# A change to a kernel

A Trainium2 kernel in raw Bass. Each change is traced through the code before it is run; then its result is given, and at the end why.

## The inputs

From the reference program:

~~~python
D_MODEL = 2048
BATCH = 1
SEQ = 256
DEPTH = 2
HG_WIDTH = D_MODEL // 4
MLA_WIDTH = D_MODEL // 2
RW_WIDTH = D_MODEL // 4
MIX_WIDTH = HG_WIDTH + MLA_WIDTH + RW_WIDTH
HG_HEAD_DIM = 128
HG_HEADS = HG_WIDTH // HG_HEAD_DIM
HG_CHUNK = 64
MLA_NOPE = 128
MLA_ROPE = 64
MLA_V = 128
MLA_HEADS = MLA_WIDTH // MLA_V
MLA_Q_RANK = 512
MLA_KV_RANK = 256
MLA_QK_DIM = MLA_NOPE + MLA_ROPE
ROPE_THETA = 10000.0
Q_BLOCK = 128
MASK_VALUE = -1e30
RW_HEAD = 64
RW_HEADS = RW_WIDTH // RW_HEAD
RW_W_RANK = 64
RW_A_RANK = 64
RW_V_RANK = 32
RW_G_RANK = 128
RW_GN_EPS = 64e-5
RW_SIZES = (RW_WIDTH, RW_WIDTH, RW_WIDTH, RW_W_RANK, RW_A_RANK, RW_G_RANK)
RW_IN = sum(RW_SIZES)
IN_SIZES = (HG_WIDTH, HG_WIDTH, HG_WIDTH, HG_WIDTH, MLA_Q_RANK, MLA_KV_RANK, MLA_ROPE, RW_IN)
IN_WIDTH = sum(IN_SIZES)
D_FF = ((8 * D_MODEL + 3 * 256 - 1) // (3 * 256)) * 256
RMS_EPS = 1e-6
kernel_name = "hymba_style_hgrn2_mla_rwkv7_hybrid"
~~~

The reference program's inputs, by name, type and shape:

~~~text
x: float32 [1, 256, 2048]
positions: int32 [1, 256]
attn_norm: float32 [2, 2048]
w_in: float32 [2, 2048, 4672]
hg_lower_bounds: float32 [2, 512]
hg_out_norm: float32 [2, 128]
mla_q_a_norm: float32 [2, 512]
mla_w_qb: float32 [2, 512, 1536]
mla_kv_a_norm: float32 [2, 256]
mla_w_kvb: float32 [2, 256, 2048]
mla_q_norm: float32 [2, 192]
mla_k_norm: float32 [2, 192]
rw_mu: float32 [2, 1792]
rw_w0: float32 [2, 512]
rw_w2: float32 [2, 64, 512]
rw_a0: float32 [2, 512]
rw_a2: float32 [2, 64, 512]
rw_g2: float32 [2, 128, 512]
rw_v0: float32 [1, 512]
rw_v1: float32 [1, 512, 32]
rw_v2: float32 [1, 32, 512]
rw_k_k: float32 [2, 512]
rw_k_a: float32 [2, 512]
rw_r_k: float32 [2, 8, 64]
rw_ln_w: float32 [2, 512]
rw_ln_b: float32 [2, 512]
w_o: float32 [2, 2048, 2048]
ffn_norm: float32 [2, 2048]
w_gate_up: float32 [2, 2048, 11264]
w_down: float32 [2, 5632, 2048]
~~~

## The kernel

This version passes the check below. Parts that the changes do not touch are left out, as marked.

~~~python
from contextlib import ExitStack
import numpy as np
import concourse.bass as bass
from concourse import mybir
F32 = mybir.dt.float32
F32R = mybir.dt.float32r
U32 = mybir.dt.uint32
I32 = mybir.dt.int32
ALU = mybir.AluOpType
ACT = mybir.ActivationFunctionType
AX = mybir.AxisListType
P = 128
D = 2048
SEQ = 256
# ... lines 15 to 77 left out
def build(nc, stream, x_in, positions, params, consts, lora, gains, rows, out):
    with ExitStack() as ctx:
# ... lines 80 to 99 left out
            hT_hi = sb("hT_hi", [P, KT, SEQ], F32R, on)
# ... lines 101 to 108 left out
        arena = sb("arena", [P, ARENA])
# ... lines 110 to 168 left out
        rw_r, rw_k, rw_v = pm[:, 0:4, :], pm[:, 4:8, :], pm[:, 8:12, :]
# ... lines 170 to 175 left out
        rw_e_r, rw_e_kk, rw_e_b = at(2048, 4, SEQ), rw_w, rw_b
        rw_factor = rw_e_r
# ... lines 178 to 229 left out
        def S(name):
            if name not in names:
                names[name] = sem(name)
            return names[name]
# ... lines 234 to 338 left out
        def _(pool):
            tt = nc.gpsimd.tensor_tensor
            steps = [0]
            chain = S("pool_steps")
            def v(ins):
                steps[0] += 1
                ins.then_inc(chain, 1)
                pool.wait_ge(chain, steps[0])
            def u(ins):
                steps[0] += 1
                ins.then_inc(chain, 1)
            def settle():
                pool.wait_ge(chain, steps[0])
            pool.dma_start(con[:, 0:P], consts[:, 0:P]).then_inc(ident_in, 16)
            pool.wait_ge(raw_in[RAW_SLOTS - 1], 16)
            pool.dma_start(con[:, P:N_CON], consts[:, P:N_CON]).then_inc(con_in, 16)
            pool.dma_start(par[:, :, :], params.rearrange("p (l n) -> p l n", l=DEPTH)).then_inc(par_in, 16)
            pool.dma_start(small[:, 200:202].bitcast(I32), positions).then_inc(pos_in, 16)
            for l in range(DEPTH):
                if l:
                    pool.wait_ge(S("hg_gate_ready"), l)
                    pool.wait_ge(S("rw_mix_lo"), l)
                pool.dma_start(row[:, 0:192], rows[l:l + 1, 0:192].broadcast_to([P, 192])).then_inc(row_in, 16)
                pool.dma_start(row[:, 192:256], rows[l:l + 1, 640:704].broadcast_to([P, ROPE])).then_inc(row_in, 16)
                pool.dma_start(lor[:, :], lora[l, :, :]).then_inc(lora_in, 16)
                if l == 0:
                    pool.wait_ge(con_in, 16)
                    for part in FOURTH[1:]:
                        v(nc.gpsimd.tensor_copy(hg_masks[part, 0, 0:32], hg_masks[part, 0, part]))
                        v(nc.gpsimd.tensor_copy(hg_masks[part, 3:8, 0:32], hg_masks[part, 3:8, part]))
                    v(tt(lev_lo[:, :, 0:HB], lev_lo[:, :, 0:HB], lev_lo[:, :, HB:RC], ALU.add))
                    v(nc.gpsimd.tensor_copy(in_upper, C("strict_up")[:, 32:33]))
                    for low in LOWER:
                        v(nc.gpsimd.memset(C("strict_lo")[low, 0:HB], 0.0))
                ro4 = ro.rearrange("p t (h d) -> p t h d", d=ROPE)
                qr4 = q_rope.rearrange("p t (h d) -> p t h d", d=ROPE)
                pool.wait_ge(row_in, 32 * (l + 1))
                pool.wait_ge(S("cs_ready"), 2)
                cos, sin = cs[:, 0, :, :], cs[:, 1, :, :]
                g1, g2 = over(row[:, 128:160], TT, 32), over(row[:, 160:192], TT, 32)
                u(tt(rope_tab[:, 0, :, :], g1, cos, ALU.mult))
                u(tt(rope_tab[:, 1, :, :], g2, sin, ALU.mult))
                u(tt(rope_tab[:, 2, :, :], g2, cos, ALU.mult))
                u(tt(rope_tab[:, 3, :, :], g1, sin, ALU.mult))
                pool.wait_ge(S("mla_in_normed"), l + 1)
                pool.wait_ge(S("hg_o_mm"), l + 1)
                pool.wait_ge(S("blocks_turned"), early_move_at(l, 2))
                v(tt(k_gained, k_rope, over(row[:, 192:256], TT, ROPE), ALU.mult))
                x1, x2 = k_gained[:, :, 0:32], k_gained[:, :, 32:64]
                k1, k2 = ro4[:, :, 8, 0:32], ro4[:, :, 8, 32:64]
                u(tt(k1, x1, cos, ALU.mult))
                u(tt(k_turned, x2, sin, ALU.mult))
                u(tt(k2, x2, cos, ALU.mult))
                settle()
                v(tt(k1, k1, k_turned, ALU.subtract))
                v(tt(k_turned, x1, sin, ALU.mult))
# ... lines 395 to 400 stand in the diff
                x1, x2 = qr4[:, :, :, 0:32], qr4[:, :, :, 32:64]
                o1, o2 = ro4[:, :, 0:8, 0:32], ro4[:, :, 0:8, 32:64]
                u(tt(o1, x1, tab(0), ALU.mult))
                u(tt(q_turned, x2, tab(1), ALU.mult))
                u(tt(o2, x2, tab(2), ALU.mult))
                settle()
                v(tt(o1, o1, q_turned, ALU.subtract))
# ... lines 408 to 413 stand in the diff
                ins.then_inc(s, 1)
                act.wait_ge(s, value)
            def half_hi(g4, s4, j, hf, w=CH):
                q = 2 * j + hf
                act.wait_ge(raw_in[j % 4], g4 * 16 + 16 * (j // 4 + 1))
                act.wait_ge(half_used, s4 * 8 + (q + 1))
                nc.scalar.activation(w_hi[:, q % HALF_RING, 0:2 * w], raw[:, j % 4, hf * 2 * w:(hf + 1) * 2 * w],
                                     ACT.Copy).then_inc(hi_done, 1)
            def split_hi(g4, s4, j, w=CH):
                half_hi(g4, s4, j, 0, w)
                half_hi(g4, s4, j, 1, w)
            def tables():
                for k in range(2):
                    act.wait_ge(S("angle_ready"), k + 1)
                    nc.scalar.activation(cs[:, k, :, :], small[:, 64 * k + 8:64 * k + 72].rearrange(
                        "p (t n) -> p t n", t=TT), ACT.Sin).then_inc(S("cs_ready"), 1)
                act.wait_ge(S("lb_shifted"), 1)
                nc.scalar.activation(small[:, 144:152], small[:, 144:152], ACT.Exp).then_inc(S("lb_exp"), 1)
            def x_hi(n, c):
                if by_dma(n, c):
                    act.wait_ge(S("moved"), 16 * x_move_at(n, c))
                    m4 = moved.rearrange("p (b k t e) -> p k t b e", b=4, k=4, t=TT)
                    for k in range(4):
                        g = n * KT + 4 * c + k
                        last = nc.scalar.activation(hT_hi[:, 4 * c + k, :].rearrange("p (t b e) -> p t b e", t=TT, b=4),
                                                    m4[:, k], ACT.Copy, scale=gain_col[:, g:g + 1])
                    last.then_inc(S("hT_hi_ready"), 1)
                    return
                act.wait_ge(S("x_turned"), turned_at(n, c))
                if n == c == 0:
                    act.wait_ge(S("gain_col_ready"), 1)
                for k in range(4):
                    last = nc.scalar.activation(hT_hi[:, 4 * c + k, :], bank(x_turn_bank(n, c), 2)[:, k * SEQ:(k + 1) * SEQ],
                                                ACT.Copy, scale=gain_col[:, n * KT + 4 * c + k:n * KT + 4 * c + k + 1])
                last.then_inc(S("hT_hi_ready"), 1)
            def x_squares(n, c):
                if n:
                    act.wait_ge(S("x_added"), added(n, c))
                    if n > 1:
                        act.wait_ge(S("act_row_ready"), sum(PAIRS) * (n // 2))
                    act.wait_ge(S("x_squares"), 8 * n + 2 * c)
                for t in range(TT):
                    if n == 0:
                        act.wait_ge(x_in_sem[c], 16)
                        if c:
                            act.wait_ge(S("x_squares"), 2 * c + t - 1)
                    nc.scalar.activation(silu[:, t, :], x[:, t, c * CH:(c + 1) * CH], ACT.Square,
                                         accum_out=small[:, 208 + 4 * t + c:209 + 4 * t + c]).then_inc(
                                             S("x_squares"), 1)
            def x_std(n):
                act.wait_ge(S("x_var"), n + 1)
                nc.scalar.activation(small[:, 218:220], small[:, 216:218], ACT.Sqrt).then_inc(S("x_std"), 1)
            def norm_tail(n, j):
                if j == 3:
                    x_hi(n, 3)
# ... lines 469 to 474 left out
            for l in range(DEPTH):
# ... lines 476 to 626 left out
                def mix_out(hf):
                    act.wait_ge(S("rw_ab_done"), ev)
                    act.wait_ge(S("mla_o_mm"), 2 * l + hf + 1)
                    nc.scalar.activation(hT_hi[:, 4 + 4 * hf:8 + 4 * hf, :], bank(4 + 2 * hf, 2).rearrange(
                        "p (h t) -> p h t", h=4), ACT.Copy).then_inc(S("mla_mix_hi"), 1)
# ... lines 632 to 640 left out
                def gt_out(k):
                    last = k == len(RW_LEVELS) - 1
                    for hf in range(2):
                        h8 = slice(8 * hf, 8 * hf + 8)
                        act.wait_ge(S("rw_gt_mm"), 10 * l + 2 * k + hf + 1)
                        g3 = bank(hf)[:, 0:8 * HB].rearrange("p (n t) -> p n t", n=8)
                        if last:
                            nc.scalar.activation(g_t[UPPER[0], h8, :], g3[UPPER[0]], ACT.Copy)
                            nc.scalar.activation(g_t[UPPER[1], h8, :], g3[UPPER[1]], ACT.Copy).then_inc(
                                S("rw_gt_ready"), 1)
                        else:
                            nc.scalar.activation(g_t[:, h8, :], g3, ACT.Copy).then_inc(S("rw_gt_ready"), 1)
# ... lines 653 to 661 left out
                nc.scalar.activation(pm[:, 13, :], pm[:, 13, :], ACT.Sigmoid).then_inc(S("rw_lora_in"), 1)
                nc.scalar.activation(pm[0:64, 12, :], pm[0:64, 12, :], ACT.Tanh).then_inc(S("rw_lora_in"), 1)
                for j in range(4):
                    nc.scalar.activation(rw_tmp[:, j, :], rw_k[:, j, :], ACT.Square,
                                         scale=par_of(l, "k_k")[:, j:j + 1]).then_inc(S("rw_kk_squares"), 1)
                up_out(1)
                for j in range(4):
                    nc.scalar.activation(rkb[:, j, :], C("ones2"), ACT.Copy, scale=par_of(l, "r_k")[:, j:j + 1]).then_inc(
                        S("rkb_ready"), 1)
                act.wait_ge(S("rw_lora_mm"), 2 * l + 1)
                for j in range(4):
                    nc.scalar.activation(rw_w[:, j, :], bank(0, 2)[:, j * SEQ:(j + 1) * SEQ], ACT.Sigmoid,
                                         bias=par_of(l, "w0")[:, j:j + 1]).then_inc(S("rw_w_ready"), 1)
                act.wait_ge(S("rw_lora_mm"), 2 * l + 2)
                for j in range(4):
                    nc.scalar.activation(rw_a[:, j, :], bank(2, 2)[:, j * SEQ:(j + 1) * SEQ], ACT.Sigmoid,
                                         bias=par_of(l, "a0")[:, j:j + 1]).then_inc(S("rw_a_ready"), 1)
                up_out(2)
                act.wait_ge(S("rw_a_ready"), 4 * ev)
                for j in range(4):
                    nc.scalar.activation(rw_factor[:, j, :], rw_a[:, j, :], ACT.Identity, bias=derived[:, l, 8 + j:9 + j],
                                         scale=par_of(l, "k_a")[:, j:j + 1]).then_inc(S("rw_factor"), 1)
                if l == 0:
                    nc.scalar.activation(v_first[:, :, :], rw_v, ACT.Copy)
                else:
                    act.wait_ge(S("rw_v1_mm"), l)
                    nc.scalar.activation(rw_bonus[0:32, 0, :], bank(2)[0:32, 0:SEQ], ACT.Copy).then_inc(S("rw_v1_ready"), 1)
                act.wait_ge(S("rw_kk_mm"), 2 * l + 1)
                nc.scalar.activation(srw[:, 128:144], bank(0)[:, 0:16], ACT.Sqrt).then_inc(S("rw_kk_norm"), 1)
                q_out(0)
                up_out(3)
                q_std()
                if l:
                    act.wait_ge(S("rw_v2_mm"), l)
                    for j in range(4):
                        nc.scalar.activation(rw_bonus[:, j, :], bank(2, 2)[:, j * SEQ:(j + 1) * SEQ], ACT.Sigmoid,
                                             bias=par_of(l, "v0")[:, j:j + 1]).then_inc(S("rw_vmix_ready"), 1)
                up_out(4)
                act.wait_ge(S("rw_exponent"), ev)
                act.wait_ge(S("rw_rk"), ev)
                nc.scalar.activation(rw_e_r, rw_b, ACT.Exp, scale=-C0).then_inc(S("rw_exp"), 1)
                nc.scalar.activation(rw_e_kk, rw_w, ACT.Exp, scale=-C0).then_inc(S("rw_exp"), 1)
                act.wait_ge(S("rw_exp"), 3 * l + 2)
                nc.scalar.activation(rw_e_b, rw_b, ACT.Exp, scale=C0).then_inc(S("rw_exp"), 1)
                nc.scalar.activation(srw[:, 48:64], srw[:, 32:48], ACT.Exp, scale=-C0).then_inc(S("rw_half_decay"), 1)
                q_out(1)
                stacked(0, v_st, 0)
                up_out(5)
                k_std(0)
                up_out(6)
                up_out(7)
                k_out(0)
                k_std(1)
                act.wait_ge(S("mla_r_turned"), 2 * l + 1)
                nc.scalar.activation(rT.rearrange("p h t -> p (h t)"), bank(6, 2), ACT.Copy).then_inc(S("mla_rT_ready"), 1)
# ... lines 717 to 724 stand in the diff
                softmax(2)
                probs_out(0)
                probs_out(1)
# ... lines 728 to 735 stand in the diff
                half_hi(g4 + (N_IN + N_PLAIN) // 4, s4 + N_IN // 4, 0, 1)
                gt_out(4)
                inverse_out()
                stacked(2, k_st, 4)
                for c in range(NC):
                    act.wait_ge(S("rw_sa_mm"), NC * l + c + 1)
                    nc.scalar.activation(sa.rearrange("p a b -> p (a b)"), bank(1)[:, 0:256], ACT.Copy).then_inc(
                        S("rw_sa_ready"), 1)
                    if c < 2:
                        half_hi(g4 + (N_IN + N_PLAIN) // 4, s4 + N_IN // 4, 1, c)
                s4o, g4o = s4 + N_IN // 4, g4 + (N_IN + N_PLAIN) // 4
                act.wait_ge(S("rw_y_centred"), ev)
                nc.scalar.activation(ysq, yc, ACT.Square).then_inc(S("rw_y_squares"), 1)
                act.wait_ge(S("rw_y_var"), ev)
                nc.scalar.activation(srw[:, 112:128], srw[:, 96:112], ACT.Sqrt).then_inc(S("rw_y_std"), 1)
                for n in range(2, N_O):
                    if n == 4:
                        act.wait_ge(S("rw_y_turned"), ev)
                        turned = bank(4, 2).rearrange("p (k i h t) -> p k i h t", k=NC, i=2, h=2)
                        placed = y_out.rearrange("p (i q) (k t) -> p q k i t", q=2, k=NC)
                        halves = (EVEN, ODD)
                        for h in range(2):
                            for q in range(2):
                                last = nc.scalar.activation(placed[halves[h], q, :, :, :], turned[halves[q], :, :, h, :], ACT.Copy)
                        last.then_inc(S("rw_y_placed"), 1)
                    split_hi(g4o, s4o, n)
                    if n == 4:
                        act.wait_ge(S("rw_out"), ev)
                        nc.scalar.activation(hT_hi[:, 12:16, :], y_out, ACT.Copy).then_inc(S("rw_mix_hi"), 1)
                    for i, k in enumerate(MIX_KEPT):
                        if n == min(4 + i, 6):
                            k4 = slice(4 * k, 4 * k + 4)
                            nc.scalar.activation(act_hi[:, k4, :], hT_hi[:, k4, :].bitcast(F32), ACT.Copy).then_inc(
                                S("mix_hi_kept"), 1)
                    if n == 7:
                        act.wait_ge(S("mix_hi_kept"), 4 * ev)
                    if n in X_HI_AT:
                        x_hi(2 * l + 1, X_HI_AT.index(n))
                        x_squares(2 * l + 1, X_HI_AT.index(n))
                g4f, s4f = g4o + N_O // 4, s4o + N_O // 4
                pair0 = sum(PAIRS) * l
                norm_of_ffn = 2 * l + 1
                for part, pairs in enumerate(PAIRS):
                    fresh = part == 0
                    makes_norm = part == len(PAIRS) - 1 and l < DEPTH - 1
                    def pair(i, first):
                        gi, si = i * 2 + g4f, i * 2 + s4f
                        for j in range(8):
                            if j == 6:
                                act.wait_ge(half_used, chunk_ends(si, 4))
                                if not (first and pair0 == 0):
                                    act.wait_ge(S("act_row_ready"), i + pair0)
                                act.wait_ge(S("rstd_ready"), norm_of_ffn + 1)
                                nc.scalar.activation(silu[:, 0, :], psum[:, 0, :], ACT.Silu, scale=rstd[:, 0:1])
                                nc.scalar.activation(silu[:, 1, :], psum[:, 1, :], ACT.Silu, scale=rstd[:, 1:2]).then_inc(
# ... lines 791 to 816 left out
        def _(dve):
            steps = [0]
            chain = sem("dve_steps")
            def v(ins):
                steps[0] += 1
                ins.then_inc(chain, 1)
                dve.wait_ge(chain, steps[0])
# ... lines 824 to 828 left out
            def vs(ins, name, value):
                ins.then_inc(S(name), 1)
                dve.wait_ge(S(name), value)
            tt, ts, stt = nc.vector.tensor_tensor, nc.vector.tensor_scalar, nc.vector.scalar_tensor_tensor
            red, rec, cp = nc.vector.tensor_reduce, nc.vector.reciprocal, nc.vector.tensor_copy
            ADD, SUB, MUL, MAX = ALU.add, ALU.subtract, ALU.mult, ALU.max
# ... lines 835 to 842 left out
            def row_blocks(src, n_move):
# ... lines 844 to 846 left out
                vs(last, "blocks_turned", n_move)
# ... lines 848 to 869 left out
            def norm_tail(n, j):
                if j == 3:
                    x_lo(n, 3)
                if j == 4:
                    dve.wait_ge(S("x_squares"), 8 * (n + 1))
                    v(red(small[:, 222:224], small[:, 208:216].rearrange("p (t c) -> p t c", t=TT), AX.X, ADD))
                    vs(ts(small[:, 216:218], small[:, 222:224], 1.0 / D, EPS, MUL, ADD), "x_var", n + 1)
                if j == 5:
                    dve.wait_ge(S("x_std"), n + 1)
                    vs(rec(rstd, small[:, 218:220]), "rstd_ready", n + 1)
            def add_x(s, j, c, n_added):
# ... lines 881 to 883 left out
                vs(tt(xs, xs, psum[:, b0:b0 + 2, :], ADD), "x_added", n_added)
                dve.sem_inc(acc_free[b0 // 2], 1)
            def tables():
# ... lines 887 to 902 left out
                vs(ts(co, co, -1.0, float(np.pi / 2), MUL, ADD), "angle_ready", 1)
# ... lines 904 to 908 left out
                vs(tt(small[:, 148:152], lb1, small[:, 136:140], SUB), "lb_shifted", 1)
# ... lines 910 to 922 left out
            for l in range(DEPTH):
# ... lines 924 to 942 left out
                def exponent(k):
# ... lines 944 to 951 left out
                    vs(tt(e[:, :, 1, :], b[:, :, 1, :], r, SUB), "hg_exponent", 8 * l + k + 1)
                def factors(k):
# ... lines 954 to 964 left out
                    vs(tt(e[:, :, 1, :], e[:, :, 1, :], qq[:, :, 1, :], MUL), "hg_factors", 7 * l + k)
# ... lines 966 to 992 left out
                def shift_rows(n, f0):
                    dve.wait_ge(S("rw_scaled"), 4 * l + n)
                    z = pm[:, f0:f0 + 4, 1:SEQ]
                    vs(tt(z, z, shifted[:, :, 0:SEQ - 1], ADD), "rw_shifted", 4 * l + n)
                flat = "p h t -> p (h t)"
                for j in range(N_IN):
# ... lines 999 to 1016 left out
                    if j == HG_GATES:
# ... lines 1018 to 1021 left out
                        vs(ts(hg_sig[:, :, :], hg_sig[:, :, :], TINY, None, MAX), "hg_sig_floor", ev)
# ... lines 1023 to 1059 left out
                    if j == HG_SQUARES:
                        dve.wait_ge(S("hg_squares"), ev)
                        v(red(small[:, 176:184], hg_sq.rearrange("p h (d n) -> p (h d) n", n=P), AX.X, ADD))
                        vs(ts(small[:, 184:192], small[:, 176:184], 1.0 / P, EPS, MUL, ADD), "hg_var", ev)
                    if j == HG_NORMED:
# ... lines 1065 to 1068 left out
                        vs(tt(hg_o, hg_o, hg_gate, MUL), "hg_o_ready", ev)
# ... lines 1070 to 1088 left out
                    if j == HG_TURN_O + 1:
                        dve.wait_ge(S("hg_mix_hi"), ev)
                        vs(tt(hT_lo[:, 0:4, :], bank(4, 2).rearrange("p (h t) -> p h t", h=4), hT_hi[:, 0:4, :].bitcast(F32),
# ... lines 1092 to 1118 left out
                def k_sums(hf):
                    dve.wait_ge(S("mla_k_squares"), 4 * l + 2 * hf + 2)
                    vs(red(small[:, 64 + 8 * hf:72 + 8 * hf], k_sq[:, hf, :, :], AX.X, ADD), "mla_k_sums", 2 * l + hf + 1)
# ... lines 1122 to 1131 left out
                def score_add(p):
                    h2, b0 = slice(2 * p, 2 * p + 2), 4 + 2 * (p % 2)
                    dve.wait_ge(S("mla_s_mm"), 8 * l + 2 * p + 2)
                    vs(tt(scores[:, h2, :], psum[:, b0:b0 + 2, 0:384], over(C("attn"), 2, 384), ADD),
# ... lines 1136 to 1142 left out
                        z = small[:, 32 + off + 2 * p:34 + off + 2 * p]
                        u(stt(z, z, -1.0, small[:, 80 + off + 2 * p:82 + off + 2 * p], MUL, MUL))
                    settle()
                    dve.sem_inc(S("mla_max"), 1)
                def probs(p):
                    h2 = slice(2 * p, 2 * p + 2)
                    dve.wait_ge(S("mla_exp"), 16 * l + 4 * p + 4)
                    for off, cols, n in parts:
                        u(rec(small[:, 64 + off + 2 * p:66 + off + 2 * p], small[:, 48 + off + 2 * p:50 + off + 2 * p]))
                    settle()
                    for h in range(2 * p, 2 * p + 2):
                        for off, cols, n in parts:
                            z = scores[:, h, cols]
                            u(ts(z, z, small[:, 64 + off + h:65 + off + h], None, MUL))
                    settle()
                    dve.sem_inc(S("mla_probs"), 1)
                def mix_lo(hf):
                    k4 = slice(4 + 4 * hf, 8 + 4 * hf)
                    dve.wait_ge(S("mla_mix_hi"), 2 * l + hf + 1)
                    vs(tt(hT_lo[:, k4, :], bank(4 + 2 * hf, 2).rearrange("p (h t) -> p h t", h=4), hT_hi[:, k4, :].bitcast(F32),
                          SUB), "mla_mix_lo", 2 * l + hf + 1)
                shift(4, 12, 2, 0)
                dve.wait_ge(S("rw_w_ready"), 4 * ev)
                v(nc.vector.tensor_tensor_scan(rw_b.rearrange(flat), C("reset"), rw_w.rearrange(flat), 0.0, MUL, ADD))
                b3 = rw_b.rearrange("p j (c i) -> p (j c) i", i=RC)
                v(ts(srw[:, 32:48], b3[:, :, RC - 1], 0.5, None, MUL))
                v(tt(b3, b3, along(srw[:, 32:48], RC), SUB))
                v(tt(rw_w, rw_b, rw_w, SUB))
                dve.sem_inc(S("rw_exponent"), 1)
                q_sums(0, 6)
                dve.wait_ge(S("rw_kk_norm"), ev)
                v(ts(srw[:, 128:144], srw[:, 128:144], 1e-12, None, MAX))
                v(rec(srw[:, 144:160], srw[:, 128:144]))
                v(cp(rw_inv.rearrange("p n (h i) -> p n h i", i=64), srw[:, 144:160].rearrange(
                    "p (n h) -> p n h", h=2).unsqueeze(3).broadcast_to([P, 8, 2, 64])))
                dve.sem_inc(S("rw_kk_scale"), 1)
                if l:
                    dve.wait_ge(S("rw_v1_mm"), l)
                    v(tt(rw_v, rw_v, v_first[:, :, :], SUB))
                q_sums(6, 8)
                dve.wait_ge(S("rw_kk_mm"), 2 * ev)
                dve.wait_ge(S("mla_rope_done"), 2 * l + 1)
                for j in range(4):
                    u(stt(rw_kk[:, j, :], bank(0, 2)[:, j * SEQ:(j + 1) * SEQ], par_of(l, "k_k")[:, j:j + 1], rw_k[:, j, :],
                          MUL, MUL))
                settle()
                dve.sem_inc(S("rw_kk_normed"), 1)
                dve.wait_ge(S("rw_factor"), 4 * ev)
                v(tt(rw_k, rw_k, rw_factor, MUL))
                v(tt(rw_tmp, rw_r, rw_k, MUL))
                dve.sem_inc(S("rw_rk"), 1)
                if l:
                    dve.wait_ge(S("rw_vmix_ready"), 4 * l)
                    v(stt(rw_v, rw_bonus, 1.0, rw_v, SUB, MUL))
                    v(tt(rw_v, v_first[:, :, :], rw_v, SUB))
# ... lines 1198 to 1205 stand in the diff
                v(tt(rw_a, rw_a, rw_e_b, MUL))
                k_sums(0)
                dve.wait_ge(S("rw_bonus_mm"), ev)
                vs(tt(rw_bonus.rearrange(flat), bank(2, 2), rw_v.rearrange(flat), MUL), "rw_bonus_done", ev)
                k_norm(0)
                k_sums(1)
                dve.wait_ge(S("rw_half_decay"), ev)
                hd = srw[:, 48:64].rearrange("p (j c) -> p j c", j=4)
                md = srw[:, 64:80].rearrange("p (j c) -> p j c", j=4)
                v(tt(md[:, :, 0:3], hd[:, :, 0:3], hd[:, :, 1:4], MUL))
                def product(k, dst, b0, mask):
                    dve.wait_ge(S("rw_m_mm"), 4 * l + k)
                    vs(tt(dst, bank(b0, 2).rearrange("p (n t) -> p n t", n=JC), over(C(mask), JC, RC), MUL),
                       "rw_m_ready", 4 * l + k)
                def turn_blocks(dst, src):
                    return nc.vector.transpose(dst.rearrange("p n t -> p (n t)"), src.rearrange("p n t -> p (n t)"))
                def level(k):
                    last = k == len(RW_LEVELS) - 1
                    for hf in range(2):
                        h8 = slice(8 * hf, 8 * hf + 8)
                        dve.wait_ge(S("rw_dinv_mm"), 10 * l + 2 * k + hf + 1)
                        d3 = bank(2 + hf)[:, 0:8 * HB].rearrange("p (n t) -> p n t", n=8)
                        if not last:
                            vs(nc.vector.copy_predicated(inv[:, h8, :], over(lev_lo[:, k, 0:HB], 8, HB).bitcast(U32), d3),
                               "rw_x", 10 * l + 2 * k + hf + 3)
                            vs(turn_blocks(inv_d[:, h8, :], inv[:, h8, :]), "rw_xt", 13 * l + 2 * k + hf + 3)
                        else:
                            for up in UPPER:
                                u(cp(inv_t[up, h8, 32:64], d3[up]))
                            settle()
                            dve.sem_inc(S("rw_xt"), 1)
                v(tt(inv, over(idst[:, 0:32], JC, HB), over(idst[:, 32:64], JC, HB), ADD))
                dve.wait_ge(S("rw_m_mm"), 4 * l + 1)
                a3 = bank(2, 2).rearrange("p (n t) -> p n t", n=JC)
                v(nc.vector.copy_predicated(inv, over(C("pair_lo")[:, 0:32], JC, HB).bitcast(U32), a3[:, :, 0:32]))
                vs(nc.vector.copy_predicated(inv, over(C("pair_lo")[:, 32:64], JC, HB).bitcast(U32), a3[:, :, 32:64]),
                   "rw_x", 10 * l + 1)
                vs(turn_blocks(inv_d, inv), "rw_xt", 13 * l + 1)
                dve.sem_inc(S("rw_x"), 1)
                dve.sem_inc(S("rw_xt"), 1)
                for low in LOWER:
                    u(cp(a_low[low], a3[low, :, 0:HB]))
                settle()
                product(1, mab, 2, "strict_lo")
# ... lines 1250 to 1258 stand in the diff
                score_add(3)
                probs(1)
                level(1)
                probs(2)
# ... lines 1263 to 1269 stand in the diff
                product(2, mak_t, 4, "strict_up")
                product(3, mrk_t, 6, "incl_up")
                level(4)
                dve.wait_ge(S("rw_xt"), 13 * ev)
                for c in range(NC):
                    dve.wait_ge(S("rw_rhs_mm"), NC * l + c + 1)
                    vs(cp(rhs.rearrange("p a b -> p (a b)"), bank(0)[:, 0:256]), "rw_rhs_ready", NC * l + c + 1)
                    if c == 0:
                        product(4, mrb_t, 6, "incl_up")
                    half_lo(s4 + N_IN // 4, c // 2, c % 2)
                    if c < NC - 1:
                        dve.wait_ge(S("rw_state_mm"), 3 * l + c + 1)
                        vs(tt(state[(c + 1) % 2], bank(2)[:, 0:256].rearrange("p (j n) -> p j n", j=4),
                              md[:, :, c:c + 1].broadcast_to([P, 4, RC]), MUL), "rw_state_ready", 3 * l + c + 1)
                dve.wait_ge(S("rw_y_mm"), ev)
                y3 = bank(6, 2).rearrange("p (n v) -> p n v", n=JC)
                v(red(srw[:, 80:96], y3, AX.X, ADD))
                v(ts(srw[:, 80:96], srw[:, 80:96], 1.0 / RC, None, MUL))
                v(tt(yc, y3, along(srw[:, 80:96], RC), SUB))
                dve.sem_inc(S("rw_y_centred"), 1)
                s4o = s4 + N_IN // 4
                dve.wait_ge(S("rw_y_squares"), ev)
                v(red(srw[:, 80:96], ysq, AX.X, ADD))
                vs(ts(srw[:, 96:112], srw[:, 80:96], 1.0 / RC, GN_EPS, MUL, ADD), "rw_y_var", ev)
                dve.wait_ge(S("rw_y_std"), ev)
                v(rec(srw[:, 80:96], srw[:, 112:128]))
                v(tt(yc, yc, along(srw[:, 80:96], RC), MUL))
                dve.sem_inc(S("rw_y_normed"), 1)
                for n in range(2, N_O):
                    c = n // 4
                    if c and n % 4 == 2:
                        add_x(s4o, 5 if c == 1 else 4 * c, c - 1, 12 * l + c)
                        x_turn_blocks(2 * l + 1, c - 1)
                    split_lo(s4o, n)
                    if n == 3:
                        dve.wait_ge(S("rw_y_placed"), ev)
                        for i in range(4):
                            u(ts(y_out[:, i, :], y_out[:, i, :], par_of(l, "ln_w")[:, i:i + 1],
                                 par_of(l, "ln_b")[:, i:i + 1], MUL, ADD))
                        settle()
                        v(tt(y_out, y_out, rw_bonus, ADD))
                        v(tt(y_out.rearrange(flat), y_out.rearrange(flat), bank(6, 2), MUL))
                        dve.sem_inc(S("rw_out"), 1)
                    if n == 4:
                        dve.wait_ge(S("rw_mix_hi"), ev)
                        vs(tt(hT_lo[:, 12:16, :], y_out, hT_hi[:, 12:16, :].bitcast(F32), SUB), "rw_mix_lo", ev)
                    for i, k in enumerate(MIX_KEPT):
                        if n == min(4 + i, 6):
                            cp(act_lo[:, 4 * k:4 * k + 4, :], hT_lo[:, 4 * k:4 * k + 4, :].bitcast(F32)).then_inc(
                                S("mix_lo_kept"), 1)
                    if n == 7:
                        dve.wait_ge(S("mix_lo_kept"), 4 * ev)
                    if n in X_HI_AT:
                        x_lo(2 * l + 1, X_HI_AT.index(n))
                s4f = s4o + N_O // 4
# ... lines 1325 to 1389 left out
        def _(pe):
# ... lines 1391 to 1478 left out
            for l in range(DEPTH):
# ... lines 1480 to 1486 left out
                def level(k):
                    if k >= 2:
                        pe.wait_ge(S("hg_masked"), 8 * l + k - 1)
                    if k == 2:
                        pe.wait_ge(S("hg_cross_ready"), ev)
                    if k == 0:
                        pe.wait_ge(S("hg_qk_ready"), ev)
                    else:
                        pe.wait_ge(S("hg_factors"), 7 * l + k)
                    left, right = ((hg_k, hg_q) if k == 0 else (hg_kend, hg_qbeg) if k == 1 else (hg_e[k % 4],) * 2)
                    b0 = 4 + 2 * (k % 2)
                    for h in range(HG_H):
                        for d in range(TT):
                            n = h * TT + d
                            if k == 1:
                                last = mm(bank(b0, 2)[:, n * P:(n + 1) * P], left[:, h, d * P:(d + 1) * P],
                                          right[:, h, d * P:(d + 1) * P], start=True, stop=True)
                                continue
                            if k in HG_NEAR:
                                for rows in FOURTH:
                                    tok = slice(d * P + rows.start, d * P + rows.stop)
                                    last = mm(bank(b0)[rows, n * 32:(n + 1) * 32], left[:, h, tok], right[:, h, tok],
                                              start=True, stop=True)
                                continue
                            for half in (EVEN, ODD):
                                tok = slice(d * P + half.start, d * P + half.stop)
                                last = mm(bank(b0)[half, n * RC:(n + 1) * RC], left[:, h, tok], right[:, h, tok],
                                          start=True, stop=True)
                    last.then_inc(S("hg_level_mm"), 1)
# ... lines 1516 to 1520 left out
                for j in range(N_IN):
# ... lines 1522 to 1546 left out
                    for k in range(8):
                        if j == HG_LEVEL_SLOT[k]:
                            level(k)
# ... lines 1550 to 1590 left out
                def k_turn(hf):
                    pe.wait_ge(S("mla_k_normed"), 2 * l + hf + 1)
                    if hf:
                        pe.wait_ge(S("mla_rT_ready"), 2 * l + 1)
                    else:
                        pe.wait_ge(S("mla_up_ready"), 8 * l + 7)
                    for h in range(4):
                        for t in range(TT):
                            last = tr(bank(4 + 2 * hf, 2)[:, h * SEQ + t * P:h * SEQ + (t + 1) * P],
                                      kvrow[:, t, (4 * hf + h) * 256:(4 * hf + h) * 256 + NOPE], ident)
                    last.then_inc(S("mla_k_turned"), 1)
# ... lines 1602 to 1702 left out
                def level_x(k):
                    last = k == len(RW_LEVELS) - 1
                    for hf in range(2):
                        ns = range(8 * hf, 8 * hf + 8)
                        pe.wait_ge(S("rw_gt_ready"), 10 * l + 2 * k + hf + 1)
                        pe.wait_ge(S("rw_x"), 10 * l + 2 * k + hf + 1)
                        if k == 0:
                            pe.wait_ge(S("rw_m_ready"), 4 * l + 1)
                        if not last:
                            near_blocks(2 + hf, ns, g_t, inv).then_inc(S("rw_dinv_mm"), 1)
                        else:
                            quarters(2 + hf, ns, lambda h, n: inv[UPPER[h], n, :],
                                     lambda h, n: g_t[UPPER[h], n, :]).then_inc(S("rw_dinv_mm"), 1)
# ... lines 1716 to 1720 left out
                pe.wait_ge(S("rw_lora_in"), 2 * ev)
                lora()
                up(2)
                pe.wait_ge(S("rw_kk_squares"), 4 * ev)
                pe.wait_ge(S("rw_w_ready"), 4 * ev)
                for t in range(TT):
                    for j in range(4):
                        n = 4 * t + j
                        last = mm(bank(0)[:, 2 * n:2 * n + 2], rw_tmp[:, j, t * P:(t + 1) * P], C("ones2")[:, 0:P:64],
                                  start=True, stop=True)
                last.then_inc(S("rw_kk_mm"), 1)
                pe.wait_ge(S("rw_a_ready"), 4 * ev)
                if l:
                    v1 = lora_of("v1")
                    pe.wait_ge(S("rw_shifted"), 4 * l + 3)
                    for k in range(4):
                        last = mm(bank(2)[0:32, 0:SEQ], v1[:, k * 32:(k + 1) * 32], rw_v[:, k, :], start=(k == 0), stop=(k == 3))
                    last.then_inc(S("rw_v1_mm"), 1)
                q_turn(0)
                up(3)
                pe.wait_ge(S("rw_kk_scale"), ev)
                for t in range(TT):
                    for j in range(4):
                        last = tr(bank(0, 2)[:, j * SEQ + t * P:j * SEQ + (t + 1) * P], rw_inv[:, 4 * t + j, :], ident)
                last.then_inc(S("rw_kk_mm"), 1)
                if l:
                    pe.wait_ge(S("rw_v1_ready"), l)
                    for j in range(4):
                        last = mm(bank(2, 2)[:, j * SEQ:(j + 1) * SEQ], lora_of("v2")[0:32, j * P:(j + 1) * P],
                                  rw_bonus[0:32, 0, :], start=True, stop=True)
                    last.then_inc(S("rw_v2_mm"), 1)
                up(4)
                q_turn(1)
                pe.wait_ge(S("rw_kk_normed"), ev)
                if l == 0:
                    pe.wait_ge(S("rw_shifted"), 4 * l + 3)
                    stack(rw_v, 0)
                pe.wait_ge(S("rw_rk"), ev)
                pe.wait_ge(S("rkb_ready"), 4 * ev)
                if l:
                    pe.wait_ge(S("rw_vmix_ready"), 4 * l)
                for j in range(4):
                    last = mm(bank(2, 2)[:, j * SEQ:(j + 1) * SEQ], rkb[:, j, :], rw_tmp[:, j, :], start=True, stop=True)
                last.then_inc(S("rw_bonus_mm"), 1)
                if l:
                    pe.wait_ge(S("rw_v_ready"), l)
                    stack(rw_v, 0)
                up(5)
                up(6)
                up(7)
                pe.wait_ge(S("rw_bonus_done"), ev)
                product(rw_kk, rw_a, 2)
                k_turn(0)
                r_turn(range(4))
                r_turn([4])
# ... lines 1776 to 1786 stand in the diff
                level_x(1)
                p_turn(0)
                p_turn(1)
                level_g(2)
                p_turn(2)
                level_x(2)
                mix(0)
                level_g(3)
                p_turn(3)
                level_x(3)
                mix(1)
                pe.wait_ge(S("rw_ab_done"), ev)
                pe.wait_ge(S("mla_mix_lo"), 2 * l + 1)
                product(rw_k, rw_kk, 4)
                level_g(4)
                pe.wait_ge(S("mla_mix_lo"), 2 * ev)
                product(rw_k, rw_r, 6)
                pe.wait_ge(S("rw_m_ready"), 4 * l + 2)
                stack(rw_k, 4)
                level_x(4)
                def each(b0, off, left, right, first=False, stop=False):
                    last = None
                    for j in range(4):
                        for hp in (EVEN, ODD):
                            last = mm(bank(b0, 2)[hp, off + j * RC:off + (j + 1) * RC], left(hp, j), right(hp, j),
                                      start=first and j == 0, stop=stop and j == 3, skip_group_check=True)
                    return last
                def in_chunk(z, c):
                    return lambda hp, j: z[hp, j, c * RC:(c + 1) * RC]
                def stacked(z, c):
                    return lambda hp, j: z[hp, NC * j + c, :]
                def pair_of(z):
                    return lambda hp, j: z[hp, j, :]
                def unit(hp, j):
                    return idst[hp, :]
                each(0, 0, stacked(mak_t, 0), stacked(v_st, 0), first=True, stop=True).then_inc(S("rw_rhs_mm"), 1)
                pe.wait_ge(S("rw_m_ready"), 4 * l + 3)
                product(rw_a, rw_r, 6)
                for c in range(NC):
                    old = pair_of(state[c % 2])
                    if c:
                        pe.wait_ge(S("rw_state_ready"), 3 * l + c)
                        each(0, 0, in_chunk(rw_kk, c), old, stop=True).then_inc(S("rw_rhs_mm"), 1)
                    if c == 0:
                        pe.wait_ge(S("rw_xt"), 13 * ev)
                    elif c < NC - 1:
                        each(2, 0, stacked(k_st, c), stacked(v_st, c), first=True)
                        each(2, 0, unit, old)
                    pe.wait_ge(S("rw_rhs_ready"), NC * l + c + 1)
                    each(1, 0, stacked(inv_t, c), pair_of(rhs), first=True, stop=True).then_inc(S("rw_sa_mm"), 1)
                    if c == 0:
                        pe.wait_ge(S("rw_stacked"), 3 * ev)
                        each(2, 0, stacked(k_st, 0), stacked(v_st, 0), first=True)
                    else:
                        each(6, 256 * c, stacked(mrk_t, c), stacked(v_st, c), first=True)
                        each(6, 256 * c, in_chunk(rw_r, c), old)
# ... lines 1843 to 1983 left out
~~~

## The check

Each version is built for the chip and then run in the instruction-level simulator with its race detector on. The run must end, and the outputs must be finite and agree with the reference within bounds. A version can fail by a data race, a semaphore race, a deadlock, NaN or inf, wrong values, a read of memory that it has not written, or a refusal by the build. The simulator fills memory that was never written with NaN and refuses most reads of bytes that still belong to an earlier tile. The race detector takes semaphore waits and drains, with what follows from them, as order. Queue order serves between TensorE's matmuls and transposes, except in the row-tile case below; on another engine it does not order a compute instruction's write after an earlier compute instruction's read, whatever the distance. It also counts as data races, when nothing orders them, two engines on one PSUM bank and 32-partition quadrant, reads included; two matmuls from different row tiles of one tiling mode into one bank and quadrant; and two Pool instructions in which different Q7 cores both read or both write the same 16 partitions, the cores being counted from each operand's start partition. A wait on an engine's compute instruction covers its earlier compute instructions. Most reads of SBUF or PSUM bytes last written under another tensor's name are refused, padding included.

## Change 1, to the kernel above

~~~diff
--- before.py
+++ after.py
@@ -395,6 +395,10 @@
                 v(tt(k2, k2, k_turned, ALU.add))
                 v(nc.gpsimd.tensor_copy(ro4[:, :, 9, :], ro4[:, :, 8, :]))
                 pool.sem_inc(S("mla_rope_done"), 1)
+                pool.wait_ge(S("rw_exp"), 3 * (l + 1))
+                v(tt(rw_r, rw_r, rw_e_r, ALU.mult))
+                tt(rw_k, rw_k, rw_e_b, ALU.mult).then_inc(S("rw_ab_done"), 1)
+                pool.wait_ge(S("rw_ab_done"), l + 1)
                 pool.wait_ge(S("mla_q_scaled"), l + 1)
                 def tab(k):
                     return rope_tab[:, k, :, :].unsqueeze(2).broadcast_to([P, TT, 8, 32])
@@ -408,6 +412,10 @@
                 v(tt(q_turned, x1, tab(3), ALU.mult))
                 v(tt(o2, o2, q_turned, ALU.add))
                 pool.sem_inc(S("mla_rope_done"), 1)
+                pool.wait_ge(S("rw_exp"), 3 * (l + 1))
+                v(tt(rw_r, rw_r, rw_e_r, ALU.mult))
+                tt(rw_k, rw_k, rw_e_b, ALU.mult).then_inc(S("rw_ab_done"), 1)
+                pool.wait_ge(S("rw_ab_done"), l + 1)
         @block.scalar
         def _(act):
             def chained(ins, s, value):
@@ -717,8 +725,8 @@
                 act.wait_ge(S("mla_r_turned"), 2 * l + 2)
                 nc.scalar.activation(rkT, bank(4)[:, 0:SEQ], ACT.Copy).then_inc(S("mla_rT_ready"), 1)
                 stacked(1, b_st, 0)
+                gt_out(0)
                 k_out(1)
-                gt_out(0)
                 softmax(0)
                 softmax(1)
                 gt_out(1)
@@ -728,8 +736,8 @@
                 gt_out(2)
                 probs_out(2)
                 softmax(3)
+                mix_out(0)
                 gt_out(3)
-                mix_out(0)
                 probs_out(3)
                 mix_out(1)
                 half_hi(g4 + (N_IN + N_PLAIN) // 4, s4 + N_IN // 4, 0, 0)
@@ -1198,8 +1206,6 @@
                     dve.sem_inc(S("rw_v_ready"), 1)
                 q_norm()
                 v(stt(rw_a, rw_a, -1.0, rw_kk, MUL, MUL))
-                dve.wait_ge(S("rw_exp"), 3 * l + 1)
-                v(tt(rw_r, rw_r, rw_e_r, MUL))
                 dve.wait_ge(S("rw_exp"), 3 * l + 2)
                 v(tt(rw_kk, rw_kk, rw_e_kk, MUL))
                 dve.wait_ge(S("rw_exp"), 3 * ev)
@@ -1250,9 +1256,9 @@
                 k_norm(1)
                 score_add(0)
                 score_max(0)
+                level(0)
                 score_add(1)
                 score_max(1)
-                level(0)
                 probs(0)
                 score_add(2)
                 score_max(2)
@@ -1263,7 +1269,6 @@
                 score_max(3)
                 level(2)
                 probs(3)
-                vs(tt(rw_k, rw_k, rw_e_b, MUL), "rw_ab_done", ev)
                 mix_lo(0)
                 level(3)
                 mix_lo(1)
@@ -1776,11 +1781,11 @@
                 pe.wait_ge(S("rw_stacked"), 3 * l + 1)
                 stack(rw_a, 0)
                 attend(0)
-                k_turn(1)
                 pe.wait_ge(S("rw_stacked"), 3 * l + 2)
                 level_g(0)
+                k_turn(1)
+                level_x(0)
                 attend(1)
-                level_x(0)
                 attend(2)
                 level_g(1)
                 attend(3)
~~~

### Trace

1. The hunks in order:
   - Pool after the key rope: adds a `rw_exp` wait, `rw_r *= rw_e_r`, `rw_k *= rw_e_b`, an increment of `rw_ab_done` and a wait on it.
   - Pool after the query rope: adds the same four lines again.
   - ACT: `gt_out(0)` goes ahead of `k_out(1)`.
   - ACT: `mix_out(0)` goes ahead of `gt_out(3)`.
   - DVE: removes the `rw_r` multiply and the wait `rw_exp >= 3l+1`.
   - DVE: `level(0)` goes ahead of `score_add(1)`.
   - DVE: removes the `rw_k` multiply that raised `rw_ab_done`.
   - PE: `k_turn(1)` goes behind `level_g(0)`, and `level_x(0)` ahead of `attend(1)`.

2. Operand legality. `rw_r`, `rw_k`, `rw_e_r` and `rw_e_b` are views of SBUF buffers, and the Trainium skill's GPSIMD page bars only PSUM for that engine. Each multiply is in place over the same partitions for every operand, so each Q7 core keeps to its own partitions. Legal.

3. Can the first Pool block hang? At l=0 it waits `rw_exp >= 3`. ACT's three Exp activations need `rw_exponent` 1 and `rw_rk` 1. DVE gives `rw_rk` after waiting `mla_rope_done >= 1`, which Pool raised just before the new block. `mla_q_scaled` is only awaited afterwards. The printed lines show no cycle here.

4. Is the first block's input complete? DVE reads `rw_r` and `rw_k` in `v(tt(rw_tmp, rw_r, rw_k, MUL))` and then raises `rw_rk`; ACT waits for that before Exp. The PE bonus product reads `rw_tmp`, not these two. The first multiplies therefore follow the earlier DVE accesses. DVE still waits `rw_exp >= 3l+2`, which covers the removed lower wait for its remaining reads.

5. PE, ACT and DVE order around level 0. PE now runs `attend(0)`, wait `rw_stacked >= 3l+2`, `level_g(0)`, `k_turn(1)`, `level_x(0)`, `attend(1)`. ACT runs `stacked(1, ...)`, `gt_out(0)`, `k_out(1)`. `gt_out(0)` needs `rw_gt_mm` 1 and 2 from `level_g(0)`, which no longer stands behind `k_turn(1)`. `k_turn(1)` needs `mla_k_normed` 2, and DVE's `k_norm(1)` precedes `score_add(0)`. DVE's `level(0)` needs `rw_dinv_mm` 1 and 2 from `level_x(0)`, now before `attend(1)`, whose scores DVE takes next. The three orders match.

6. `mix_out(0)` before `gt_out(3)`: PE issues `mix(0)` before `level_g(3)`, after `level_x(2)`, whose input `gt_out(2)` comes earlier on ACT. DVE likewise puts `mix_lo(0)` before `level(3)`. No cycle appears; the bodies of `mix` and `attend` are left out.

7. Does the pair of Pool blocks do the work twice? Both sit in the straight body of `for l in range(DEPTH)`, with no condition. At l=0, block one makes `rw_k = k*e_b`, `rw_r = r*e_r`, `rw_ab_done = 1`. Block two waits `rw_exp >= 3`, already true, and multiplies again: `rw_k = k*e_b^2`, `rw_r = r*e_r^2`, then `rw_ab_done = 2`. The removed DVE lines did each multiply once. The second application is surplus.

8. Who orders the second writes against readers? PE executes `pe.wait_ge(S("rw_ab_done"), ev)` with ev = 1 at l=0, then `product(rw_k, rw_kk, 4)`, and later `product(rw_k, rw_r, 6)` and `stack(rw_k, 4)`. Value 1 comes from block one. Block two's writes follow `mla_rope_done` 2, so even a reader that waited for that count learns nothing of them. `mla_mix_lo` comes from DVE after ACT and PE work, with no printed wait on block two. The last increment, to 2, is demanded by no l=0 reader.

9. Could Pool's own closing wait help? `pool.wait_ge(S("rw_ab_done"), l + 1)` asks for 1 again in block two and passes at once. It neither waits for the second `rw_k` write nor holds PE back. At l=1 the count starts from 2, so PE's wait for 2 is met even before layer 1's first block: both of that layer's scalings are then unordered with PE's reads.

10. Increment ambiguity: every `rw_ab_done` increment comes from Pool in program order, so the stale count acts mainly by letting readers through early. The hidden arena reuse of `rw_e_r` cannot be judged.

11. Weighing: the reorders on ACT, DVE and PE close. The duplicated block gives squared decay factors, so values would be off as well, but its unordered write of `rw_k` and `rw_r` against PE's reads exists on every schedule and is met already in layer 0, before any output comparison. The forecast is a data race.

Verdict before the run: it fails with a data race (chance of passing: 2 in 100).

### Result

The version failed with a data race.

~~~text
RaceCondition: Single-core race (core 0)
WRITE(hT_hi) without proper synchronization with prior op READ(arena) which is Pool instruction #44, but this WRITE is only synchronized with Pool instructions through #42.
Prior Instruction I-1235 :  PL TensorTensor wait:S[pool_steps]>=30 out=[dt.float32@arena_set+17408:[[30720, 128], [1, 1024]]] in=[dt.float32@arena_set+17408:[[30720, 128], [1, 1024]], dt.float32@arena_set+1024:[[30720, 128], [1, 1024]]] op=AluOpType.mult  update:S[rw_ab_done]++1
Current Instruction I-1805 : ACT Activation wait:S[mla_o_mm]>=1 out=[dt.float32r@hT_hi_set+1024:[[4096, 128], [1, 1024]]] in=[dt.float32@psum_set+2048:[[4096, 128], [1, 1024]], 0, 1, 0] func=ActivationFunctionType.Copy  update:S[mla_mix_hi]++1
~~~

## Trying a fix

Steps 7 to 9 found it. Prior I-1235, Pool #44 behind `pool_steps` 30, is block two's `rw_k` multiply, reading `rw_e_b` at arena+1024. Current I-1805 is `mix_out(0)`, overwriting aliased bytes through `hT_hi`+1024. Its Pool coverage ends at #42, before block two.

~~~diff
--- before.py
+++ after.py
@@ -413,8 +413,4 @@
                 v(tt(o2, o2, q_turned, ALU.add))
                 pool.sem_inc(S("mla_rope_done"), 1)
-                pool.wait_ge(S("rw_exp"), 3 * (l + 1))
-                v(tt(rw_r, rw_r, rw_e_r, ALU.mult))
-                tt(rw_k, rw_k, rw_e_b, ALU.mult).then_inc(S("rw_ab_done"), 1)
-                pool.wait_ge(S("rw_ab_done"), l + 1)
         @block.scalar
         def _(act):
~~~

One block per layer leaves one scaling and makes `rw_ab_done` equal `l + 1`, so the waits in `mix_out` and on PE cover both multiplies. The query rope now always follows the kept block, which adds no cycle in the printed lines. The remaining risk is that `rw_ab_done` no longer carries DVE's progress through `probs(3)`; `mla_o_mm` and `mla_mix_lo` likely supply that order. A pass is likely. Chance of passing: 88 in 100.

The patched version passed the check.

The pass confirms that one Pool block per layer is enough, and that the ACT, DVE and PE reorders pass together; none of them was tested alone, and the patched version was not run on a chip. It cures the fault and keeps the move to Pool. As in the failed version, the query rope stands behind the `rw_exp` wait. Removing the first block instead would be another place to mend.

## Why change 1 failed

By the check, a write needs order, from waits or drains and what follows from them, behind another engine's earlier read of the same bytes. Before the change, DVE's single `rw_k` multiply raised `rw_ab_done` itself, so the awaited count meant that the read was finished. A chip is harmed too: the engines run independently, so ACT can overwrite the operand, and by the code the second multiply applies the factors twice even without an overlap. Not run.

The trace in hindsight. Steps 7 to 9 decided it: the block stands twice, and the awaited count comes from the first copy. The last clause of step 9 goes too far. In layer 1 block one stands ahead of the query rope and its `mla_rope_done`. The coverage through #42 in layer 0 already reaches past block one by some wait other than the one on `rw_ab_done`, and PE's reads of `rw_k` follow `mix_out(0)` through `mla_mix_lo`. So block one is likely covered in layer 1 too, by waits in lines left out, and only block two is not. The pair differs, though: step 8 looked at PE's reads of `rw_k`, while the message names ACT's write in `mix_out(0)`, behind a wait on the same count that the trace did not follow. Step 10 set arena reuse aside for `rw_e_r`; the message shows it for `rw_e_b`. The PE race is likely but unnamed. The squared factors of step 7 were not seen in a run, and an ACT overwrite could change them. The patched version has neither fault and keeps the ACT, DVE and PE reorders, so its pass closes steps 5 and 6 for the check.

To carry over. When a change moves or repeats a block that raises a counting semaphore, check that it runs as often as its work calls for, and that the count each waiter asks for is reached only after the last access that the waiter depends on. Follow every waiter on that count, including engines that reuse the operands' storage.
